# A change to a kernel

A Trainium2 kernel in raw Bass. Each change is traced through the code before it is run; then its result is given, and at the end why.

## The inputs

From the reference program:

~~~python
D_MODEL = 1024
BATCH = 1
SEQ = 256
DEPTH = 1
F32 = jnp.float32
EPS = 1e-6
PLE_DIM = 256
A_HEADS = 8
A_HEAD_DIM = 64
A_WIDTH = A_HEADS * A_HEAD_DIM
MOBA_BLOCK = 256
MOBA_TOPK = 3
MOBA_QCHUNK = 16
SSD_D_INNER = D_MODEL
SSD_HEAD_DIM = 64
SSD_HEADS = SSD_D_INNER // SSD_HEAD_DIM
SSD_GROUPS = 2
SSD_D_STATE = 128
SSD_CONV = 4
SSD_CHUNK = 256
SSD_CONV_DIM = SSD_D_INNER + 2 * SSD_GROUPS * SSD_D_STATE
MOE_GROUPS = 4
MOE_EXPERTS_PER_GROUP = 4
MOE_EXPERTS = MOE_GROUPS * MOE_EXPERTS_PER_GROUP
MOE_TOPK = 2
MOE_D_FF = 512
OFF_Q = 0
OFF_K = OFF_Q + A_WIDTH
OFF_V = OFF_K + A_WIDTH
OFF_Z = OFF_V + A_WIDTH
OFF_XBC = OFF_Z + SSD_D_INNER
OFF_DT = OFF_XBC + SSD_CONV_DIM
OFF_GA = OFF_DT + SSD_HEADS
OFF_GB = OFF_GA + D_MODEL
IN_DIM = OFF_GB + D_MODEL
HEAD_DIM = 64
QBLOCK = 128
EPS_2 = 1e-5
SWA_HEADS = 8
SWA_KV_HEADS = 2
SWA_WINDOW = 128
DIFF_HEADS = 4
NSA_HEADS = 8
NSA_KV_HEADS = 2
CMP_BLOCK = 32
CMP_STRIDE = 16
CMP_HIDDEN = 256
SEL_BLOCK = 64
SEL_TOPN = 16
def setup_inputs(seed=0):
    out = dict(first_inputs(seed))
    for name, value in second_inputs(seed + 1).items():
        if name != "x":
            out[name + "_2"] = value
    return out
def setup_inputs(seed=0):
    import zlib
    import numpy as np
    out = dict(_drawn_inputs(seed))
    spreads = {}
    factors = {'d_skip': 3.87,
     'ssd_norm_g': 2.725,
     'b_rg': 64.0,
     'b_re': 7.096,
     'b_in_2': 4.597,
     'sinks_2': 6.363,
     'diff_lambda_2': 5.271,
     'diff_subln_g_2': 2.838,
     'cmp_pos_2': 8.0,
     'cmp_b1_2': 40.077,
     'cmp_b2_2': 31.769,
     'router_b_2': 5.079,
     'exp_b1_2': 8.0,
     'exp_b2_2': 8.0,
     'ffn_norm_g': 3.987}
    for name, (base, spread) in spreads.items():
        noise = np.random.default_rng([zlib.crc32(name.encode()), seed]).standard_normal(out[name].shape)
        drawn = base * np.exp(spread * noise) if base else spread * noise
        out[name] = jnp.asarray(drawn.astype(out[name].dtype))
    for name, factor in factors.items():
        out[name] = (out[name] * factor).astype(out[name].dtype)
    return out
~~~

## The kernel

This version passes the check below. Parts that the changes do not touch are left out, as marked.

~~~python
from contextlib import ExitStack
import numpy as np
P = 128
T = 256
NT = T // P
D = 1024
KD = D // P
RING = 6
PASS = 4
SLOT = 4096
BIG = 1e30
R_BIG = 12484
# ... lines 13 to 16 left out
def build(nc, a):
# ... lines 18 to 25 left out
    NE1, NE2 = 16, 32
    ctx = ExitStack()
    with ctx:
        sems = {}
        def sem(name):
            if name not in sems:
                sems[name] = ctx.enter_context(nc.semaphore(name))
            return sems[name]
        def sb(name, cols, dt=F32, parts=P):
            return ctx.enter_context(nc.sbuf_tensor(name, [parts, cols], dt))[:, :]
        ring = sb("ring", RING * SLOT)
        X = sb("x_resid", NT * D).rearrange("p (t n) -> p t n", t=NT)
# ... lines 38 to 43 stand in the diff
        PT = r_at.rearrange("p (b m q) -> p b m q", b=2, m=8)
        AT = r_at.rearrange("p (k t) -> p k t", k=KD)
        ident = sb("ident", P)
        DM = sb("dist_causal", 512).rearrange("p (t k) -> p t k", t=2)
        DMW = sb("dist_window", 512).rearrange("p (t k) -> p t k", t=2)
        r_u = sb("r_u", 2048)
# ... lines 50 to 55 left out
        iota = sb("iota", P)
        io32 = iota[:, 0:32]
        ones = sb("ones", 256)
        VT = sb("vec_T", P)
# ... lines 60 to 65 stand in the diff
        lamv = sb("lambda_b", 256)
        sub_g = sb("subln_b", P)
        cb2 = sb("cmp_b2_b", 64)
# ... lines 69 to 71 left out
        wr1 = r_wr1[:, 0:KD * 20].rearrange("p (k n) -> p k n", k=KD)
# ... lines 73 to 81 left out
        sizes = sb("sizes", 34, mybir.dt.int32)
        r_big = sb("r_big", R_BIG)
# ... lines 84 to 110 left out
        HID = take(2048).rearrange("p (b n) -> p b n", b=2)
        GS = take(1024)
        SG = take(1024)
        US = take(1024)
        ACC = take(2048).rearrange("p (t n) -> p t n", t=2)
        b1q = r_big[:, 0:1024].rearrange("p (b n) -> p b n", b=2)
        HIDT = r_big[:, 1024:3072].rearrange("p (b n) -> p b n", b=2)
        HIDF = HID.rearrange("p b n -> p (b n)")
        HTF = HIDT.rearrange("p b n -> p (b n)")
        GSG = r_big[:, 7168:9216]
        lgT = r_big[:, 2048:2304]
        pick = r_big[:, 3072:3584].rearrange("p (b t s) -> p b t s", b=2, t=NT)
        tri = r_big[:, 3072:3584].rearrange("p (t k) -> p t k", t=NT)
        pickT = r_big[:, 3584:3840]
        YS = r_at[:, 0:1024]
        XG = r_at[:, 1024:2048].rearrange("p (k s) -> p k s", k=KD)
# ... lines 127 to 156 left out
        G12 = sb("mod_gates", 2048).rearrange("p (g n) -> p g n", g=2)
        mod_sum = G12[:, 1].rearrange("p (b n) -> p b n", b=2)
# ... lines 159 to 165 stand in the diff
            return w[r0:r0 + nk * P, c0:c0 + n].rearrange("(t p) n -> p t n", p=P)
        items, item_at = [], {}
# ... lines 168 to 172 left out
        for m, (nm, c0) in zip(mods_early[0:6], (("k", W1["k"]), ("v", W1["v"]), ("z0", W1["z"]), ("z1", W1["z"] + 512),
                                                 ("x0", W1["xbc"]), ("x1", W1["xbc"] + 512))):
# ... lines 175 to 203 left out
        for nm, c0, n in (("qa", W2["qa"], 512), ("kva", W2["kva"], 256), ("qb", W2["qb"], 512), ("kb", W2["kb"], 512),
                          ("vb", W2["vb"], 512), ("qc", W2["qc"], 512), ("kvc", W2["kvc"], 256),
                          ("kvs", W2["kvc"] + 256, 256), ("kvw", W2["kvw"], 256)):
# ... lines 207 to 235 left out
        n_s1 = len(seq)
# ... lines 237 to 255 left out
        base_pd2 = len(seq) + 3 * n1_exp
        PD = sem("products_done")
        pair_free = [sem("pair0_free"), sem("pair1_free")]
        gate_free, up_free = sem("gate_psum_free"), sem("up_psum_free")
        slot_loaded = [sem(f"slot{i}_loaded") for i in range(RING)]
        def pair(name):
            return ps[steps[name] % 2]
# ... lines 263 to 267 left out
        def add_maps(kind, tag, w=64):
# ... lines 269 to 300 left out
        def fill_range(c, part):
            at = 4 * (c - n_att1 - 1) + 2 * part
# ... lines 303 to 327 left out
        in_grp = rt_s[:, 194:202].rearrange("p (t n) -> p t n", t=NT)
# ... lines 329 to 335 stand in the diff
        def size_of(eng, e):
# ... lines 337 to 346 stand in the diff
                    with eng.If(size == c):
                        body(w)
        def smallest_first(eng, size, body):
            with eng.If(size == 0):
                body(H4)
            with eng.Else():
                with eng.If(size == 1):
                    body(H2)
                with eng.Else():
                    with eng.If(size == 2):
                        body(P)
                    with eng.Else():
                        body(T)
        @block.sync
        def _(sp):
            loads = {}
            def load(dst, src, s="vectors_loaded"):
                loads[s] = loads.get(s, 0) + 1
                sp.dma_start(dst, src).then_inc(sem(s), 16)
            def ring_load(j, ap, nk, n, wait):
                if wait is not None:
                    sp.wait_ge(PD, wait)
# ... lines 369 to 391 left out
            load(vr2[0:32, :], a["cmp_pos_2"][0].rearrange("j (l r) d -> (j l) (r d)", r=2))
            load(vr2[32:40, :], a["c_2"][0].rearrange("(r n) -> r n", n=P))
            for j in range(RING):
# ... lines 395 to 402 stand in the diff
            for half in range(2):
                load(cb2T[64 * half:64 * half + 64, :], a["cmp_b2_2"][0, 0].rearrange("(n o) -> n o", o=1), "small_loaded")
            for dst, src in ((dtb, a["dt_bias"][0]), (alog, a["a_log"][0]), (dsk, a["d_skip"][0]),
# ... lines 406 to 420 left out
            wd = a["w_down"][0].rearrange("e f d -> (e f) d")
# ... lines 422 to 428 stand in the diff
            def pair1(i, wait_of):
                for k in range(6):
                    expert1((j + k) % RING, k % 3, 2 * i + k // 3, wait_of(k))
# ... lines 432 to 436 left out
            sp.wait_ge(sem("h2_ready"), 1)
# ... lines 438 to 455 left out
            def expert2(slot, part, e, wait):
                sp.wait_ge(PD, wait)
                if part < 4:
                    src, nk = w1e[bass.ds(e * D + 2 * P * part, 2 * P), :], 2
                else:
                    src, nk = w2e[bass.ds(e * D + 512 * (part - 4), 512), :], 4
                dst = ring[:, slot * SLOT:(slot + 1) * SLOT].rearrange("p (t n) -> p t n", t=nk)
                sp.dma_start(dst, src.rearrange("(t p) n -> p t n", p=P)).then_inc(slot_loaded[slot], 16)
            j = base_exp2
            b1e = a["exp_b1_2"][0].rearrange("e (q n) -> (e q) n", q=4)
            def pair2(i, wait_of, first=False):
                for k in range(12):
                    if k % 6 == 0 and not first:
                        sp.wait_ge(PD, wait_of(k))
                        sp.dma_start(b1q[0:97:32, k // 6], b1e[bass.ds(8 * i + 4 * (k // 6), 4), :])\
                            .then_inc(sem(f"b1_loaded{k // 6}"), 16)
                    expert2((j + k) % RING, k % 6, 2 * i + k // 6, wait_of(k))
# ... lines 473 to 482 left out
            def link(ins):
                cnt[0] += 1
                ins.then_inc(sem("pool_step"), 1)
                pool.wait_ge(sem("pool_step"), cnt[0])
# ... lines 487 to 516 left out
        def _(act):
            s = nc.scalar
            cnt = {}
            def link(ins, name="act_step"):
                cnt[name] = cnt.get(name, 0) + 1
                ins.then_inc(sem(name), 1)
                act.wait_ge(sem(name), cnt[name])
            def products(name):
                act.wait_ge(PD, done_value(name))
            def freed(ins, name):
                ins.then_inc(pair_free[steps[name] % 2], 1)
                act.wait_ge(pair_free[steps[name] % 2], steps[name] // 2 + 1)
# ... lines 529 to 542 left out
            def attention(c0, c1):
                for c in range(c0, c1):
# ... lines 545 to 557 left out
                    rows = 15 if kind == "cmp" else P
# ... lines 559 to 562 left out
            def table(func):
# ... lines 564 to 587 left out
            act.wait_ge(sem("small_loaded"), 16 * n_small)
# ... lines 589 to 607 left out
            act.wait_ge(PD, done_value("wo1"))
# ... lines 609 to 617 left out
            def rows_of(b, e):
                got = ps[b - 1].rearrange("p (k s) -> p k s", k=KD)
                def body(w):
                    n = min(w, P)
                    act.wait_ge(sem(f"gathered{b}"), e + 1)
                    s.copy(XG[:, :, 0:n], got[:, :, 0:n]).then_inc(sem(f"xg_ready{b}"), 1)
                return body
            def turned(b, half, e, w):
                act.wait_ge(sem(f"hidden_turned{b}"), b * e + (half + 1))
                s.copy(HIDT[:, half, 0:4 * w], ps[2 - b][:, 0:4 * w]).then_inc(sem(f"hiddenT_ready{b}"), 1)
            def hidden_T2(e, w):
                act.wait_ge(sem("hidden_turned2"), e + 1)
                n = min(8 * w, 1024)
                ins = s.copy(HTF[:, 0:n], ps[0][:, 0:n])
# ... lines 632 to 659 stand in the diff
                products(f"pg{h}")
# ... lines 661 to 670 left out
            for nm, dst in (("ka", ka), ("ksl", ksl), ("kwn", kwn)):
                products(nm)
                src = pair(nm)[:, 0:256]
# ... lines 674 to 739 left out
            act.dma_start(YS[0:32, :], a["exp_b2_2"][0]).then_inc(sem("b2_loaded"), 16)
# ... lines 741 to 748 left out
            with looped(act, 0, NE2) as e:
                size = size_of(act, e)
                def body(w):
                    rows, n = (H2, 512) if w == H4 else (P, 512) if w == H2 else (P, 1024)
                    if w == T:
                        act.wait_ge(sem("up_times_gate"), e + 1)
                        ins = s.activation(GSG, GSG, ACT.Sigmoid, scale=1.702)
                    else:
                        act.wait_ge(sem("gate_limited"), e + 1)
                        ins = s.activation(SG[0:rows, 0:n], GS[0:rows, 0:n], ACT.Sigmoid, scale=1.702)
# ... lines 759 to 765 stand in the diff
            rms(X, 1, "rms_ready", scr=XN[:, 0])
        @block.vector
        def _(dve):
            v = nc.vector
            cnt = {}
            def link(ins, name="dve_step"):
                cnt[name] = cnt.get(name, 0) + 1
                ins.then_inc(sem(name), 1)
                dve.wait_ge(sem(name), cnt[name])
            def flag(name):
                cnt[name] = cnt.get(name, 0) + 1
                dve.sem_inc(sem(name), 1)
            def products(name):
                dve.wait_ge(PD, done_value(name))
            def freed(ins, name):
                ins.then_inc(pair_free[steps[name] % 2], 1)
                dve.wait_ge(pair_free[steps[name] % 2], steps[name] // 2 + 1)
# ... lines 783 to 791 left out
            def scaled_T(names, scale, shift, ready):
                for h in range(2):
                    products(names[h])
                    for k in range(4):
                        kk = 4 * h + k
                        src = pair(names[h])[:, 256 * k:256 * k + 256]
                        if shift is None:
                            ins = v.tensor_scalar(XT[:, kk], src, scale[:, kk:kk + 1], None, ALU.mult)
                        else:
                            ins = v.tensor_scalar(XT[:, kk], src, scale[:, kk:kk + 1], shift[:, kk:kk + 1], ALU.mult,
                                                  ALU.add)
                        if k < 3:
                            link(ins)
                    freed(ins, names[h])
                flag(ready)
# ... lines 807 to 836 left out
            def outputs(c):
# ... lines 838 to 916 left out
            dve.wait_ge(sem("small_loaded"), 16 * n_small)
# ... lines 918 to 996 left out
            for h in range(2):
# ... lines 998 to 1001 left out
                if h == 0:
# ... lines 1003 to 1008 stand in the diff
                link(v.memset(comb0[:, :, 0:1], before_all))
# ... lines 1010 to 1013 left out
            link(v.tensor_tensor(out=stackI, in0=ident[:, 0:32], in1=ident[:, 32:64], op=ALU.add))
# ... lines 1015 to 1027 stand in the diff
                products(part)
                freed(v.tensor_copy(lgT, pair(part)[:, 0:256]), part)
# ... lines 1030 to 1039 left out
            def ranks(n, step_name):
                link(v.tensor_scalar(sel_off[:, :, 0:n], sel[:, :, 0:n], 2.0 * T, -(2.0 * T + 1.0), ALU.mult, ALU.add))
# ... lines 1042 to 1053 stand in the diff
            logit_rows("rp1", "rt1")
            freed(v.tensor_tensor(out=lg1, in0=pair("rt1")[:, 0:40].rearrange("p (t n) -> p t n", t=NT),
                                  in1=over(rb1.unsqueeze(1), [P, NT, 20]), op=ALU.add), "rt1")
# ... lines 1057 to 1076 left out
            def weights1():
                dve.wait_ge(sem("route_exped"), 1)
# ... lines 1079 to 1083 left out
                link(v.tensor_tensor(out=w1, in0=w0, in1=exps1[:, :, 4], op=ALU.mult))
                for q, w in enumerate((w0, w1)):
# ... lines 1086 to 1092 stand in the diff
            def start_experts(b):
                picks(b, 0, 0)
# ... lines 1095 to 1097 left out
                dve.sem_inc(sem(f"ys_ready{b}"), 1)
# ... lines 1099 to 1109 left out
            dve.sem_inc(sem("pickT_ready1"), 1)
            dve.sem_inc(sem("sg_free"), 1)
            with looped(dve, 0, n1_exp // 2) as i:
                for k in range(2):
                    e = 2 * i + k
                    dve.wait_ge(PD, 3 * e + (n_s1 + 1))
                    picks(1, e + 1, 1 - k)
                    dve.wait_ge(PD, 3 * e + (n_s1 + 2))
# ... lines 1118 to 1126 stand in the diff
                    dve.wait_ge(sem("outputs_added1"), e + 1)
            add_outputs(1, n1_exp, X)
            dve.wait_ge(sem("outputs_added1"), n1_exp + 1)
            flag("moe1_added")
            for h in range(2):
                products(f"pp{h}")
# ... lines 1133 to 1138 left out
            dve.wait_ge(sem("p_loaded"), 16 * n_p)
# ... lines 1140 to 1153 left out
            for j in range(2):
                for h in range(2):
                    for r in range(2):
                        src = kraw[64 * h:64 * h + 64, j]
# ... lines 1158 to 1178 left out
            def merge2(b, h):
                products(f"y{b}{h}")
                gate = gates2[b, h]
# ... lines 1182 to 1207 left out
            for b in (2, 1):
                for h in range(2):
# ... lines 1210 to 1220 stand in the diff
                freed(v.tensor_tensor(out=halves(MRG, h), in0=two(f"no{h}"), in1=g1, op=ALU.mult), f"no{h}")
                link(v.tensor_tensor(out=halves(X, h), in0=halves(X, h), in1=halves(MRG, h), op=ALU.add))
# ... lines 1223 to 1245 left out
            dve.sem_inc(sem("outputs_added2"), 1)
            def hidden2(e, w):
                dve.wait_ge(PD, 6 * e + (base_pd2 + 4))
                if w == T:
# ... lines 1250 to 1254 left out
                    gate, up, sig, out = GSG, HIDF, GSG, HIDF
                else:
                    rows, n = (H2, 512) if w == H4 else (P, 512) if w == H2 else (P, 1024)
                    gate, up, sig, out = [x[0:rows, 0:n] for x in (GS, US, SG, HIDF)]
                    g_in, u_in = {H4: (ps[0][0:H2, 0:512], ps[0][H2:P, 0:512]), H2: (ps[0][:, 0:512], ps[0][:, 512:1024]),
                                  P: (ps[0], ps[1])}[w]
                    v.tensor_scalar(gate, g_in, 7.0, None, ALU.min).then_inc(sem("gate_limited"), 1)
# ... lines 1262 to 1269 left out
                v.tensor_tensor(out=out, in0=up, in1=sig, op=ALU.mult).then_inc(sem("hidden_ready2"), 1)
            def outputs_of_all(e):
                dve.wait_ge(PD, 6 * e + (base_pd2 + 6))
# ... lines 1273 to 1277 left out
                v.memset(YS, 0.0).then_inc(sem("ys_ready2"), 1)
            with looped(dve, 0, NE2 // 2) as i:
                for k in range(2):
                    e = 2 * i + k
                    dve.wait_ge(PD, 6 * e + (base_pd2 + 1))
                    picks(2, e + 1, 1 - k)
                    def body(w):
                        hidden2(e, w)
                        dve.wait_ge(sem("hidden_ready2"), e + 1)
                        add_outputs(2, e, ACC)
                        if w == T:
                            dve.wait_ge(sem("outputs_added2"), e + 2)
                            outputs_of_all(e)
# ... lines 1291 to 1294 left out
            dve.wait_ge(sem("outputs_added2"), NE2 + 2)
# ... lines 1296 to 1302 left out
        def _(pe):
# ... lines 1304 to 1312 left out
            def slot(j, nk, n=None):
                pe.wait_ge(slot_loaded[j % RING], uses_before(j))
# ... lines 1315 to 1318 left out
            def lin_T(name, w, xT, nct, nk=KD, c0=0, bias=None):
# ... lines 1320 to 1328 left out
                ins.then_inc(PD, 1)
            def lin_N(name, w, xT, n, nk=KD, c0=0, bias=None):
# ... lines 1331 to 1338 left out
                ins.then_inc(PD, 1)
            def transposes(name, src, k0, n=4):
# ... lines 1341 to 1348 stand in the diff
            def fill(c, part):
                for n in fill_range(c, part):
# ... lines 1351 to 1367 left out
            def attention(c0, c1):
# ... lines 1369 to 1379 left out
                for c in range(c0, c1):
# ... lines 1381 to 1385 left out
                    rows = 15 if cmp else P
# ... lines 1387 to 1408 left out
            pe.wait_ge(sem("vectors_loaded"), 16 * n_vec)
# ... lines 1410 to 1436 left out
            pe.wait_ge(sem("small_loaded"), 16 * n_small)
# ... lines 1438 to 1445 left out
            ins.then_inc(PD, 1)
            for k in range(4):
# ... lines 1448 to 1451 left out
                ins.then_inc(PD, 1)
# ... lines 1453 to 1457 left out
            mm(o[:, 16:32], U[:, 1, P:T], da[:, 16:32], start=False, stop=True).then_inc(PD, 1)
            def cum_rows(g):
# ... lines 1460 to 1465 left out
                ins.then_inc(PD, 1)
# ... lines 1467 to 1502 left out
                pe.wait_ge(pair_free[steps[f"mt{h}"] % 2], steps[f"mt{h}"] // 2 + 1)
# ... lines 1504 to 1511 stand in the diff
                for k in range(KD):
                    q = 32 * (k % 4)
                    ins = mm(o[q:q + 32, 0:256], rows[k], XT[:, k], start=(k < 4), stop=(k >= 4))
                ins.then_inc(PD, 1)
            def logits_back(name, turn, n):
# ... lines 1517 to 1520 left out
                ins.then_inc(PD, 1)
            def rows_back(name, t):
# ... lines 1523 to 1525 left out
                ins.then_inc(PD, 1)
            def ranks(n, step_name, turn):
# ... lines 1528 to 1531 left out
                mm(o[:, n:2 * n], tri[:, 1, P:T], sel[:, 1, 0:n], start=True, stop=True).then_inc(PD, 1)
            logits("rp1", [r_wr1[:, 20 * k:20 * k + 32] for k in range(KD)])
            rows_back("hb0", 0)
            logits_back("rt1", 1, 20)
# ... lines 1536 to 1574 stand in the diff
                                for t in range(w // P):
# ... lines 1576 to 1582 stand in the diff
                    return [(ps[0][H4 * q:H4 * q + H4, 0:512], x32, q, H4) for q in range(4)]
                if w == H2:
                    return [(ps[0][H2 * (q % 2):H2 * (q % 2) + H2, 512 * (q // 2):512 * (q // 2) + 512], x64, q, H2)
# ... lines 1586 to 1589 left out
            def up_of_all(e, buf):
# ... lines 1591 to 1593 left out
                pe.sem_inc(sem("whole_expert_begun"), 1)
# ... lines 1595 to 1603 left out
                ins.then_inc(PD, 4)
            def up_slot(j, n, i, size, e, buf):
                pe.wait_ge(slot_loaded[(j + n) % RING], value_of(j + n, i, 6))
                w_ = ring[:, ((j + n) % RING) * SLOT:((j + n) % RING + 1) * SLOT].rearrange("p (t n) -> p t n", t=2)
                def body(w):
                    if w == T:
                        up_of_all(e, buf)
                    else:
# ... lines 1612 to 1636 left out
                        ins.then_inc(PD, 1)
# ... lines 1638 to 1640 left out
            def turn_hidden2(e, size):
                def body(w):
                    if w == T:
                        pe.wait_ge(sem("xg_ready2"), e + 2)
                        for c in range(2 * KD):
                            ins = nc.tensor.transpose(pairs[:, P * c:P * c + P], HIDF[:, P * c:P * c + P], ident)
                    elif w == H4:
                        for c in range(4):
                            ins = nc.tensor.transpose(ps[0][:, H2 * c:H2 * c + H2], HIDF[0:H2, P * c:P * c + P],
                                                      ident[0:H2, 0:H2])
                    else:
                        for c in range(8 * w // P):
                            ins = nc.tensor.transpose(ps[0][:, P * c:P * c + P], HIDF[:, P * c:P * c + P], ident)
                    ins.then_inc(sem("hidden_turned2"), 1)
                in_turn(pe, size, body)
            def down_of_all():
# ... lines 1657 to 1662 left out
                pe.drain().then_inc(PD, 2)
            def down_slot(j, half, i, size):
                pe.wait_ge(slot_loaded[(j + half) % RING], value_of(j + half, i, 6))
                w_ = ring[:, ((j + half) % RING) * SLOT:((j + half) % RING + 1) * SLOT].rearrange("p (t n) -> p t n", t=4)
                def body(w):
                    if w == T:
                        down_of_all()
                        return
                    if w == P:
                        with nc.Fori(0, 2, engines=[pe.engine]) as o_:
                            for f in range(3):
                                at = P * (4 * half + f)
                                mm(pairs[:, bass.ds(o_ * 512 + 2048, 512)], HTF[:, at:at + P],
                                   W2_all[:, bass.ds(o_ * 512 + D * (4 * half + f), 512)],
                                   start=(half == 0 and f == 0), stop=False)
                        at = P * (4 * half + 3)
                        for o_ in range(2):
                            ins = mm(ps[2][:, 512 * o_:512 * o_ + 512], HTF[:, at:at + P],
                                     w_[:, 3, 512 * o_:512 * o_ + 512], start=False, stop=(half == 1))
                        ins.then_inc(PD, 1)
                        return
                    for o_ in range(2):
                        for f in range(4):
                            per = w // H4
                            x = f // per
                            at = 2 * w * f + w * half
                            ins = mm(ps[2][w * x:w * x + w, 512 * o_:512 * o_ + 512], HTF[:, at:at + w],
                                     w_[:, f, 512 * o_:512 * o_ + 512], start=(half == 0 and f % per == 0),
                                     stop=(half == 1 and (f + 1) % per == 0))
                    ins.then_inc(PD, 1)
                in_turn(pe, size, body, (H4, H2, P, T) if half else (H4, H2, P))
            def gather1(e, buf):
# ... lines 1695 to 1699 left out
                ins.then_inc(sem("gathered1"), 1)
# ... lines 1701 to 1707 left out
            def scatter1(e, size):
                pe.wait_ge(sem("ys_ready1"), e + 1)
                def body(w):
                    if w == T:
                        pe.drain().then_inc(sem("scattered1"), 1)
# ... lines 1713 to 1724 stand in the diff
                for t in range(NT):
                    for h in range(2):
# ... lines 1727 to 1755 stand in the diff
                gather1(e + 1, 1 - buf)
# ... lines 1757 to 1763 stand in the diff
                pe.wait_ge(sem("xg_ready2"), e + 1)
                for n in range(4):
                    up_slot(j, n, i, size, e, buf)
# ... lines 1767 to 1772 left out
                pe.wait_ge(sem("hiddenT_ready2"), e + 1)
# ... lines 1774 to 1780 stand in the diff
                    i, par = divmod(e, PASS)
                    expert1(i, par, j0 + 3 * par, e, size_of(pe, e), size_of(pe, e - 1))
                pe.wait_ge(sem("pickT_ready1"), n + 1)
# ... lines 1784 to 1795 left out
            pe.wait_ge(sem("p_loaded"), 16 * n_p)
# ... lines 1797 to 1802 left out
            for i in mods_late:
# ... lines 1804 to 1813 left out
                ins.then_inc(PD, 1)
# ... lines 1815 to 1864 left out
            def gate(b, h):
                lin_N(f"g{b}{h}", slot(J[f"gm{b}{h}"], KD), XT, 512, bias=seg(9 + 2 * b + h))
# ... lines 1867 to 1930 left out
~~~

## The check

Each version is built for the chip and then run in the instruction-level simulator with its race detector on. The run must end, and the outputs must be finite and agree with the reference within bounds. A version can fail by a data race, a semaphore race, a deadlock, NaN or inf, wrong values, a read of memory that it has not written, or a refusal by the build. The simulator fills memory that was never written with NaN and refuses most reads of bytes that still belong to an earlier tile.

## Change 1, to the kernel above

~~~diff
--- before.py
+++ after.py
@@ -38,6 +38,7 @@
         XT = sb("x_T", KD * T).rearrange("p (k t) -> p k t", k=KD)
         r_mix = sb("r_mix", 2048)
         XN = r_mix.rearrange("p (t n) -> p t n", t=NT)
+        XN_by_rows = r_mix.rearrange("p (t q k) -> p t k q", t=NT, k=KD)
         SC = r_mix.rearrange("p (b h k) -> p b h k", b=2, h=4)
         MRG = XN
         r_at = sb("r_at", 2048)
@@ -60,6 +61,7 @@
         VT2 = sb("vec_T2", 40)
         modT = sb("mod_T", 32)
         eps = sb("eps", 2)
+        gain1 = sb("ffn_gain", KD)
         dtb, alog, dsk = sb("dt_bias_b", 16), sb("a_log_b", 16), sb("d_skip_b", 16)
         rb1, rb2 = sb("router_bias1", 20), sb("router_bias2", 32)
         snk, nsnk = sb("sinks_b", 8), sb("neg_sinks_b", 8)
@@ -159,7 +161,7 @@
         gate_sum = r_at[:, 0:1024].rearrange("p (b n) -> p b n", b=2)
         growA = G12[:, 0]
         growF = r_u[:, 0:1024]
-        slots_of = r_u[:, 1024:1536]
+        slot_table = {1: r_big[:, 2304:2816], 2: r_u[:, 1024:1536]}
         pairs = ctx.enter_context(nc.psum_tensor("pairs", [P, 4096], F32))[:, :]
         ps = [pairs[:, 1024 * i:1024 * i + 1024] for i in range(4)]
         def blk(w, r0, nk, c0, n):
@@ -329,7 +331,7 @@
         wts1 = rt_s[:, 202:208].rearrange("p (n t) -> p n t", t=NT)
         lg2 = rt_s[:, 128:192].rearrange("p (t n) -> p t n", t=NT)
         sum2 = rt_s[:, 192:194]
-        n_vec, n_small, n_p = 11, 19, 20
+        n_vec, n_small, n_p = 11, 20, 20
         block = ctx.enter_context(nc.Block())
         H2 = P // 2
         H4 = P // 4
@@ -337,10 +339,6 @@
             return eng.value_load(sizes[0:1, bass.ds(e + 1, 1)], min_val=0, max_val=3)
         def looped(eng, start, end):
             return nc.Fori(start, end, engines=[eng.engine], hint_back_edge=True)
-        def by_size(eng, size, body):
-            for c, w in enumerate((H2, P, T)):
-                with eng.If(size == c):
-                    body(w)
         def in_turn(eng, size, body, widths=(32, 64, 128, 256)):
             for c, w in enumerate((H4, H2, P, T)):
                 if w in widths:
@@ -395,8 +393,9 @@
                 ap, nk, n = front1[j]
                 ring_load(j, ap, nk, n, None)
             load(wdt[:, :, :], blk(w_in, 0, KD, W1["dt"], 16), "small_loaded")
-            load(wr1[:, :, 0:4], blk(a["w_rg"][0], 0, KD, 0, 4), "small_loaded")
-            load(wr1[:, :, 4:20], blk(a["w_re"][0], 0, KD, 0, 16), "small_loaded")
+            load(wr1[:, :, 0:4], a["w_rg"][0].rearrange("(p t) n -> p t n", p=P), "small_loaded")
+            load(wr1[:, :, 4:20], a["w_re"][0].rearrange("(p t) n -> p t n", p=P), "small_loaded")
+            load(gain1, a["ffn_norm_g"][0].rearrange("(p t) -> p t", p=P), "small_loaded")
             load(wr2[:, :, :], blk(a["router_w_2"][0], 0, KD, 0, 32), "small_loaded")
             for j in range(2):
                 load(cw2[:, j], blk(a["cmp_w2_2"][0, j], 0, 2, 0, 64), "small_loaded")
@@ -422,7 +421,8 @@
             def expert1(slot, kind, e, wait):
                 w, nk, n = ((wg, KD, 512), (wu, KD, 512), (wd, 4, 1024))[kind]
                 sp.wait_ge(PD, wait)
-                src = w[bass.ds(e * (nk * P), nk * P), :].rearrange("(t p) n -> p t n", p=P)
+                rows = w[bass.ds(e * (nk * P), nk * P), :]
+                src = rows.rearrange("(t p) n -> p t n" if kind == 2 else "(p t) n -> p t n", p=P)
                 dst = ring[:, slot * SLOT:(slot + 1) * SLOT].rearrange("p (t n) -> p t n", t=nk)
                 sp.dma_start(dst, src).then_inc(slot_loaded[slot], 16)
             j = n_front1
@@ -632,28 +632,32 @@
                 if w == T:
                     ins = s.copy(HTF[:, 1024:2048], ps[1])
                 ins.then_inc(sem("hiddenT_ready2"), 1)
-            def outputs_and_picks(b, e, w, pd_down):
-                n = 512 if b == 1 and w == H2 else 1024
+            def outputs_out(b, e, w, pd_down):
+                n = 512 if b == 1 and w <= H2 else 1024
                 if b == 1 or w != T:
                     act.wait_ge(PD, pd_down)
                     s.copy(YS[:, 0:n], ps[2][:, 0:n]).then_inc(sem(f"ys_ready{b}"), 1)
+            def picks_out(b, e):
                 act.wait_ge(sem(f"pick_turned{b}"), e + 1)
                 s.copy(pickT, ps[1][:, 0:256]).then_inc(sem(f"pickT_ready{b}"), 1)
-            act.wait_ge(sem("gathered1"), 1)
-            by_size(act, size_of(act, 0), rows_of(1, 0))
+            smallest_first(act, size_of(act, 0), rows_of(1, 0))
             with looped(act, 0, n1_exp) as e:
                 size, size_next = size_of(act, e), size_of(act, e + 1)
-                def body(w):
+                def gate(w):
                     act.wait_ge(PD, 3 * e + (n_s1 + 1))
                     act.wait_ge(sem("sg_free"), e + 1)
-                    s.activation(SG[:, 0:4 * w], ps[0][:, 0:4 * w], ACT.Silu).then_inc(gate_free, 1)
+                    if w == H4:
+                        ins = s.activation(SG[0:H2, 0:256], ps[0][H2:P, 0:256], ACT.Silu)
+                    else:
+                        ins = s.activation(SG[:, 0:4 * w], ps[0][:, 0:4 * w], ACT.Silu)
+                    ins.then_inc(gate_free, 1)
                     turned(1, 0, e, w)
-                    by_size(act, size_next, rows_of(1, e + 1))
-                    outputs_and_picks(1, e, w, 3 * e + (n_s1 + 3))
-                by_size(act, size, body)
-            for h in range(2):
-                products(f"p{h}")
-                freed(s.copy(XT[:, 4 * h:4 * h + 4], pair(f"p{h}")), f"p{h}")
+                def outputs(w):
+                    outputs_out(1, e, w, 3 * e + (n_s1 + 3))
+                smallest_first(act, size, gate)
+                smallest_first(act, size_next, rows_of(1, e + 1))
+                smallest_first(act, size, outputs)
+                picks_out(1, e)
             products("ptr")
             freed(s.copy(pT, pair("ptr")[:, 0:512]), "ptr")
             for h in range(2):
@@ -759,7 +763,8 @@
                     ins.then_inc(sem("sig_ready"), 1)
                     rows_of(2, e + 1)(P)
                     hidden_T2(e, w)
-                    outputs_and_picks(2, e, w, 6 * e + (base_pd2 + 6))
+                    outputs_out(2, e, w, 6 * e + (base_pd2 + 6))
+                    picks_out(2, e)
                 smallest_first(act, size, body)
             table(ACT.Sqrt)
             act.wait_ge(sem("moe2_added"), 1)
@@ -1003,6 +1008,12 @@
                     mod_added(6)
                     mod_added(7)
                     mod_scale(24, 24)
+            def slots_of_sizes(table):
+                for c, w in enumerate((H4, H2)):
+                    link(v.tensor_copy(table[:, P * c:P * c + P].rearrange("p (q s) -> p q s", s=w),
+                                       iota[:, 0:w].unsqueeze(1).broadcast_to([P, P // w, w])))
+                link(v.tensor_copy(table[:, 2 * P:4 * P].rearrange("p (q s) -> p q s", s=P),
+                                   iota.unsqueeze(1).broadcast_to([P, 2, P])))
             def routing_ahead(n, before_all):
                 link(v.memset(rank[:, :, 32:33], -1.0))
                 link(v.memset(rank[:, :, n:n + 1], -1.0))
@@ -1015,13 +1026,14 @@
             for q in range(2, 4):
                 link(v.tensor_tensor(out=stackI, in0=stackI, in1=ident[:, 32 * q:32 * q + 32], op=ALU.add))
             routing_ahead(n1_exp, 0.0)
+            slots_of_sizes(slot_table[1])
             for h in range(2):
                 products(f"wo{h}")
                 freed(v.tensor_tensor(out=halves(X, h), in0=two(f"wo{h}"), in1=halves(X, h), op=ALU.add), f"wo{h}")
             flag("resid_ready")
             scale_rows(XN, src=X)
             flag("h2n_ready")
-            scaled_T(("ht0", "ht1"), VT[:, 8:16], None, "h2_ready")
+            scaled_T(("ht0", "ht1"), gain1, None, "h2_ready")
             def over(x, shape):
                 return x.broadcast_to(shape)
             def logit_rows(part, name):
@@ -1042,12 +1054,9 @@
                 products(step_name)
                 cum = pair(step_name)[:, 0:2 * n].rearrange("p (t e) -> p t e", t=NT)
                 some = rt_s[0:1, 194:194 + n] if n == NE2 else rt_s[0:1, 210:210 + n]
-                if n == NE2:
-                    link(v.tensor_scalar(some, cum[0:1, 0], float(P // 4), None, ALU.is_gt))
-                    link(v.scalar_tensor_tensor(out=some, in0=cum[0:1, 0], scalar=float(P // 2), in1=some,
-                                                op0=ALU.is_gt, op1=ALU.add))
-                else:
-                    link(v.tensor_scalar(some, cum[0:1, 0], float(P // 2), None, ALU.is_gt))
+                link(v.tensor_scalar(some, cum[0:1, 0], float(P // 4), None, ALU.is_gt))
+                link(v.scalar_tensor_tensor(out=some, in0=cum[0:1, 0], scalar=float(P // 2), in1=some,
+                                            op0=ALU.is_gt, op1=ALU.add))
                 link(v.scalar_tensor_tensor(out=sizes[0:1, 1:n + 1], in0=cum[0:1, 0], scalar=float(P), in1=some,
                                             op0=ALU.is_gt, op1=ALU.add))
                 freed(v.tensor_tensor(out=rank[:, :, 0:n], in0=cum, in1=sel_off[:, :, 0:n], op=ALU.add), step_name)
@@ -1086,7 +1095,7 @@
                     link(v.tensor_tensor(out=one[q], in0=one[q], in1=over(w.unsqueeze(2), [P, NT, 16]), op=ALU.mult))
                 link(v.tensor_tensor(out=comb[:, :, 0:16], in0=one[0], in1=one[1], op=ALU.add))
             def picks(b, e, buf):
-                slots = iota if b == 1 else slots_of[:, bass.ds(size_of(dve, e) * P, P)]
+                slots = slot_table[b][:, bass.ds(size_of(dve, e) * P, P)]
                 for t in range(NT):
                     ins = v.tensor_scalar(pick[:, buf, t], slots, rank[:, t, bass.ds(e, 1)], None, ALU.is_equal)
                 ins.then_inc(sem(f"picked{b}"), 1)
@@ -1118,9 +1127,13 @@
                     dve.wait_ge(gate_free, e + 1)
                     def body(w):
                         n = 4 * w
-                        v.tensor_tensor(out=HID[:, 0, 0:n], in0=ps[1][:, 0:n], in1=SG[:, 0:n], op=ALU.mult)\
-                            .then_inc(sem("hidden_ready1"), 1)
-                    by_size(dve, size_of(dve, e), body)
+                        if w == H4:
+                            ins = v.tensor_tensor(out=HID[0:H2, 0, 0:256], in0=ps[0][0:H2, 0:256], in1=SG[0:H2, 0:256],
+                                                  op=ALU.mult)
+                        else:
+                            ins = v.tensor_tensor(out=HID[:, 0, 0:n], in0=ps[1][:, 0:n], in1=SG[:, 0:n], op=ALU.mult)
+                        ins.then_inc(sem("hidden_ready1"), 1)
+                    smallest_first(dve, size_of(dve, e), body)
                     dve.wait_ge(sem("hidden_ready1"), e + 1)
                     dve.sem_inc(sem("sg_free"), 1)
                     add_outputs(1, e, X)
@@ -1210,11 +1223,7 @@
                     merge2(b, h)
             routing_ahead(NE2, 1.0)
             link(v.memset(ACC, 0.0))
-            for c, w in enumerate((H4, H2)):
-                link(v.tensor_copy(slots_of[:, P * c:P * c + P].rearrange("p (q s) -> p q s", s=w),
-                                   iota[:, 0:w].unsqueeze(1).broadcast_to([P, P // w, w])))
-            link(v.tensor_copy(slots_of[:, 2 * P:4 * P].rearrange("p (q s) -> p q s", s=P),
-                               iota.unsqueeze(1).broadcast_to([P, 2, P])))
+            slots_of_sizes(slot_table[2])
             for h in range(2):
                 products(f"no{h}")
                 g1 = G12[:, 0, 512 * h:512 * h + 512].unsqueeze(1).broadcast_to([P, 2, 512])
@@ -1341,8 +1350,8 @@
                 out = begin(name).rearrange("p (c t) -> p c t", t=T)
                 for k in range(n):
                     for t in range(NT):
-                        ins = nc.tensor.transpose(out[:, k, P * t:P * t + P], src[:, t, P * (k0 + k):P * (k0 + k) + P],
-                                                  ident)
+                        cols = src[:, t, k0 + k] if len(src.shape) == 4 else src[:, t, P * (k0 + k):P * (k0 + k) + P]
+                        ins = nc.tensor.transpose(out[:, k, P * t:P * t + P], cols, ident)
                 ins.then_inc(PD, 1)
             def seg(s_, off=0):
                 return 32 * (s_ % 4), 512 * (s_ // 4) + off
@@ -1504,8 +1513,8 @@
             for h in range(2):
                 lin_N(f"wo{h}", slot(I[f"wo{h}"], KD), AT1, 512)
             pe.wait_ge(sem("h2n_ready"), 1)
-            transposes("ht0", XN, 0)
-            transposes("ht1", XN, 4)
+            transposes("ht0", XN_by_rows, 0)
+            transposes("ht1", XN_by_rows, 4)
             pe.wait_ge(sem("h2_ready"), 1)
             def logits(part, rows):
                 o = begin(part)
@@ -1536,39 +1545,56 @@
             rows_back("hb1", 1)
             ranks(n1_exp, "rk1", 1)
             all_free("rk1")
-            def half_up(j, load_value, dst, size):
+            def slot1(j, nk):
+                return ring[:, (j % RING) * SLOT:(j % RING + 1) * SLOT].rearrange("p (t n) -> p t n", t=nk)
+            def half_up(j, load_value, e, size, up):
                 pe.wait_ge(slot_loaded[j % RING], load_value)
-                w_ = ring[:, (j % RING) * SLOT:(j % RING + 1) * SLOT].rearrange("p (t n) -> p t n", t=KD)
+                w_, dst = slot1(j, KD), ps[1 if up else 0]
                 def body(w):
-                    if w == H2:
-                        parts = [(dst[H2 * h:H2 * h + H2, 0:256], lambda k: XG[:, k, 0:H2], 256 * h, 256)
+                    if up and w != H4:
+                        pe.wait_ge(sem("pickT_ready1"), e + 1)
+                    if w == H4:
+                        both = (w_, slot1(j - 1, KD))
+                        parts = [(ps[0][H4 * q:H4 * q + H4, 0:256], lambda k: XG[:, k, 0:H4], both[q // 2], 256 * (q % 2), 256)
+                                 for q in range(4)]
+                    elif w == H2:
+                        parts = [(dst[H2 * h:H2 * h + H2, 0:256], lambda k: XG[:, k, 0:H2], w_, 256 * h, 256)
                                  for h in range(2)]
                     elif w == P:
-                        parts = [(dst[:, 0:512], lambda k: XG[:, k], 0, 512)]
+                        parts = [(dst[:, 0:512], lambda k: XG[:, k], w_, 0, 512)]
                     else:
-                        parts = [(dst[:, 512 * t:512 * t + 512], lambda k, t=t: XT[:, k, P * t:P * t + P], 0, 512)
+                        parts = [(dst[:, 512 * t:512 * t + 512], lambda k, t=t: XT[:, k, P * t:P * t + P], w_, 0, 512)
                                  for t in range(NT)]
                     for k in range(KD):
-                        for out, stat, c0, n in parts:
-                            ins = mm(out, stat(k), w_[:, k, c0:c0 + n], start=(k == 0), stop=(k == KD - 1))
-                    ins.then_inc(PD, 1)
-                by_size(pe, size, body)
+                        for out, stat, rows, c0, n in parts:
+                            ins = mm(out, stat(k), rows[:, k, c0:c0 + n], start=(k == 0), stop=(k == KD - 1))
+                    ins.then_inc(PD, 2 if w == H4 else 1)
+                in_turn(pe, size, body, (H4, H2, P, T) if up else (H2, P, T))
             def turn_hidden(size):
                 src = HID[:, 0]
                 def body(w):
-                    for c in range(4 * w // P):
-                        ins = nc.tensor.transpose(ps[1][:, P * c:P * c + P], src[:, P * c:P * c + P], ident)
+                    if w == H4:
+                        for c in range(2):
+                            ins = nc.tensor.transpose(ps[1][:, H2 * c:H2 * c + H2], src[0:H2, P * c:P * c + P],
+                                                      ident[0:H2, 0:H2])
+                    else:
+                        for c in range(4 * w // P):
+                            ins = nc.tensor.transpose(ps[1][:, P * c:P * c + P], src[:, P * c:P * c + P], ident)
                     ins.then_inc(sem("hidden_turned1"), 1)
-                by_size(pe, size, body)
+                in_turn(pe, size, body)
             def half_down(j, load_value, size):
                 pe.wait_ge(slot_loaded[j % RING], load_value)
-                w_ = ring[:, (j % RING) * SLOT:(j % RING + 1) * SLOT].rearrange("p (t n) -> p t n", t=4)
+                w_ = slot1(j, 4)
                 def body(w):
-                    for f in range(4):
+                    for f in (0, 2, 1, 3) if w == H4 else range(4):
                         beg, end = f == 0, f == 3
                         for h in range(2):
                             cols = w_[:, f, 512 * h:512 * h + 512]
-                            if w == H2:
+                            if w == H4:
+                                at, to = H2 * (f % 2) + H4 * (f // 2), H2 * h + H4 * (f // 2)
+                                ins = mm(ps[2][to:to + H4, 0:512], HTF[:, at:at + H4], cols, start=(f % 2 == 0),
+                                         stop=(f % 2 == 1))
+                            elif w == H2:
                                 at = P * (f % 2) + H2 * (f // 2)
                                 ins = mm(ps[2][H2 * h:H2 * h + H2, 0:512], HTF[:, at:at + H2], cols, start=beg, stop=end)
                             else:
@@ -1576,7 +1602,7 @@
                                     ins = mm(ps[2 + t][:, 512 * h:512 * h + 512],
                                              HTF[:, 512 * t + P * f:512 * t + P * f + P], cols, start=beg, stop=end)
                     ins.then_inc(PD, 1)
-                by_size(pe, size, body)
+                in_turn(pe, size, body)
             def up_parts(w):
                 x32, x64, x128 = [lambda k, n=n: XG[:, k, 0:n] for n in (H4, H2, P)]
                 if w == H4:
@@ -1713,12 +1739,12 @@
                         return
                     for t in range(NT):
                         for h in range(2):
-                            r = slice(H2 * h, H2 * h + H2) if w == H2 else slice(0, P)
-                            y = YS[r, 0:512] if w == H2 else YS[:, 512 * h:512 * h + 512]
+                            r = slice(H2 * h, H2 * h + H2) if w <= H2 else slice(0, P)
+                            y = YS[r, 0:512] if w <= H2 else YS[:, 512 * h:512 * h + 512]
                             ins = mm(ps[2 + t][:, 512 * h:512 * h + 512], pickT[r, P * t:P * t + P], y, start=True,
                                      stop=True)
                     ins.then_inc(sem("scattered1"), 1)
-                by_size(pe, size, body)
+                in_turn(pe, size, body)
             def scatter2(e):
                 pe.wait_ge(sem("ys_ready2"), e + 1)
                 pe.wait_ge(sem("pickT_ready2"), e + 1)
@@ -1727,29 +1753,18 @@
                         ins = mm(ps[2 + t][:, 512 * h:512 * h + 512], pickT[:, P * t:P * t + P],
                                  YS[:, 512 * h:512 * h + 512], start=True, stop=True)
                 ins.then_inc(sem("scattered2"), 1)
-            def turn_picks1(buf, size):
-                def body(w):
-                    for t in range(NT):
-                        o = ps[1][:, P * t:P * t + P]
-                        if w == H2:
-                            for h in range(2):
-                                ins = mm(o[H2 * h:H2 * h + H2, :], pick[:, buf, t, 0:H2], ident, start=True, stop=True)
-                        else:
-                            ins = nc.tensor.transpose(o, pick[:, buf, t], ident)
-                    ins.then_inc(sem("pick_turned1"), 1)
-                by_size(pe, size, body)
-            def turn_picks2(buf):
+            def turn_picks(b, buf):
                 for t in range(NT):
                     ins = nc.tensor.transpose(ps[1][:, P * t:P * t + P], pick[:, buf, t], ident)
-                ins.then_inc(sem("pick_turned2"), 1)
+                ins.then_inc(sem(f"pick_turned{b}"), 1)
             def value_of(j, i, nk):
                 return 16 * (PASS * nk // RING) * i + uses_before(j)
             def expert1(i, par, j, e, size, size_before):
                 buf = par % 2
                 pe.wait_ge(sem("xg_ready1"), e + 1)
-                half_up(j, value_of(j, i, 3), ps[0], size)
+                half_up(j, value_of(j, i, 3), e, size, False)
+                half_up(j + 1, value_of(j + 1, i, 3), e, size, True)
                 pe.wait_ge(sem("pickT_ready1"), e + 1)
-                half_up(j + 1, value_of(j + 1, i, 3), ps[1], size)
                 scatter1(e, size_before)
                 pe.wait_ge(sem("hidden_ready1"), e + 1)
                 turn_hidden(size)
@@ -1757,7 +1772,7 @@
                 pe.wait_ge(sem("outputs_added1"), e + 1)
                 pe.wait_ge(sem("hiddenT_ready1"), e + 1)
                 half_down(j + 2, value_of(j + 2, i, 3), size)
-                turn_picks1(buf, size)
+                turn_picks(1, buf)
             def expert2(i, par, j, e, size):
                 buf = par % 2
                 pe.wait_ge(sem(f"b1_loaded{buf}"), 16 * (PASS // 2) * i + 16 * (par // 2) + 16)
@@ -1774,7 +1789,7 @@
                 for half in range(2):
                     down_slot(j + 4, half, i, size)
                 pe.wait_ge(sem("xg_ready2"), e + 2)
-                turn_picks2(buf)
+                turn_picks(2, buf)
             def experts1(j0, n):
                 gather1(0, 0)
                 for e in range(n):
~~~

### Trace

1. Hunks in order.
- `XN_by_rows` is a strided view of `r_mix`. `gain1` is a new [128, 8] SBUF tensor.
- `slot_table` gives path 1 `r_big[:, 2304:2816]` and keeps `r_u` for path 2.
- `n_small` goes from 19 to 20. `by_size` is deleted.
- `wr1`, `gain1`, and expert gate and up weights load as `(p t)`.
- Scalar engine: `outputs_and_picks` is split, the expert loop becomes gate/rows/outputs/picks, and the `p0`/`p1` loop is deleted.
- Vector engine: `slots_of_sizes`, four sizes for both paths, `picks` by table, and a 32-wide hidden product.
- PE: strided transposes for `ht0`/`ht1`, 32-wide branches in `half_up`, `turn_hidden`, `half_down`, `scatter1`, and a common `turn_picks`.

2. Load count. One extra load signals `small_loaded`, the `gain1` line, and `n_small` rises by one. All three printed waits use `16 * n_small`, so the count balances, and `gain1` is written before its read in `scaled_T`. Growth is 8 fp32 columns, 32 bytes per partition.

3. Do features still match weights? `"p (t q k) -> p t k q"` sends column 8q+k to [k][q]. A transpose of `src[:, t, k0 + k]` puts feature 8q+k on partition q of `XT[:, k]`. `(p t)` puts weight row 8p+t on partition p, tile t, and `gain1` uses the same order. The router and the size-T expert agree. `XG` comes through `rows_back` and `gather1`, whose bodies are left out; nothing printed contradicts their taking the order from `XT`. `w_down` keeps `(t p)` because kind 2 is separate, and its contraction is over d_ff. The transposes' input steps 8 elements along the free dimension only, with partitions still from dim 0.

4. Sizes. For counts 20, 50, 100, 200 the three compares give 0, 1, 2, 3. `size_of` allows 0 to 3. `slot_table` blocks are 0: iota mod 32, 1: iota mod 64, 2 and 3: iota. That matches (H4, H2, P, T).

5. PD at 32 wide. The gate call of `half_up` has widths (H2, P, T), so at H4 it only waits on its slot. The up call then gives `then_inc(PD, 2)`. With `half_down` giving 1, the total is 3 per expert, as 3e + n_s1 + 3 needs. For e=0 the scalar engine's gate wait n_s1+1 and the vector engine's n_s1+2 are met together.

6. Data at 32 wide. `both = (w_, slot1(j - 1, KD))`, so up lands on partitions 0-63 of `ps[0]` and gate on 64-127, with quadrant 32a holding d_ff 256a to 256a+255. Gate is read by the scalar engine and signals `gate_free`; the vector engine waits for that before reading `ps[0][0:H2]`. So the two readers of this bank do not overlap. The product reads one PSUM input and one SBUF input.
Transposed column 64c+32a+s holds d_ff 256a+128c+p. In `half_down`, f = 2a+c gives `at` = 64c+32a, which is right. Outputs sit at partition 64h+32a. `start` applies at f = 0 and 2, `stop` at f = 1 and 3, one group per quadrant for each h and a, so one group's start clears only its own quadrant. `scatter1` contracts 64 rows, summing both a parts through the repeated slots. It closes arithmetically.

7. `ps[1]` reuse. In the wider widths the up product writes `ps[1]`, and `pe.wait_ge(sem("pickT_ready1"), e + 1)` comes first. At H4 up goes to `ps[0]`, and the same wait follows before `turn_hidden` writes `ps[1]`. The old ordering survives.

8. Scalar engine loop order. For each e: gate, `turned`, next rows, outputs, picks. PE's matching order is `turn_hidden`, `gather1(e + 1)`, `half_down`, `turn_picks`. No cycle shows. Moving picks out of the branch keeps one `pickT_ready1` increment per trip.

9. `slot_table[1]` occupies 2304-2815 of `r_big`. `lgT` ends at 2304, `pick` and `tri` begin at 3072, and path 1 uses `HTF[:, 0:1024]`, columns 1024-2047. These do not collide. Whether attention data from lines 84 to 110 is still live when the table is written cannot be read, as those lines are left out.

10. The deleted loop. Removed is
`products(f"p{h}")` and `freed(s.copy(XT[:, 4 * h:4 * h + 4], pair(f"p{h}")), f"p{h}")`.
Is this copy re-added anywhere? The next added lines are `def outputs`, three `smallest_first` calls and `picks_out(1, e)`, then `products("ptr")`. No later hunk names `p0` or `p1`. The wait, the copy and two `pair_free` increments are gone.

11. Do the steps `p0` and `p1` still exist? The old code evaluated `done_value("p0")` and `steps["p0"]`, so both names are in the sequence, and no hunk edits `seq` or the PE lines following `experts1`. PE's own issue of them is in left-out, unaltered lines.
`freed` makes the accounting visible: each step adds one to `pair_free[steps[name] % 2]`, and its issuer waits for `steps[name] // 2 + 1`, the number of steps on that parity up to it. Suppose `p0` has step number 2m: the pair stands at m before it and should reach m+1. Now it stays at m. The next step on that parity, 2m+2, raises it to m+1 while its `freed` waits for m+2.

12. Who stalls? After the experts the scalar engine goes to `products("ptr")` and `freed(..., "ptr")`, then `pg0` and `pg1`; the vector engine has `pp0` and `pp1`. All use the same threshold, so a later step on a short parity can never satisfy its wait unless a missing increment arrives, and none is left to give it. If PE's left-out `begin` waits for the pair too, PE stops sooner, which is the same result. `XT` would also hold the old MoE input for the PLE gate, but no output forms first.

13. Weighing. The 32-wide path is consistent in printed lines; the early write into `r_big` is only a possible hazard, with its deciding lines unseen. The lost `pair_free` increments are certain on every schedule. The forecast is that the first MoE completes and the run then stops for ever around `p0`, `p1` and `ptr`.

Verdict before the run: it deadlocks (chance of passing: 5 in 100).

### Result

The version failed with a data race.

~~~text
RaceCondition: Single-core race (core 0)
WRITE(sizes) without proper synchronization with prior op READ(sizes) which is Activation_sequencer instruction #106, but this WRITE is only synchronized with Activation_sequencer instructions through #101.
Prior Instruction I-649 : ACT TensorLoad wait:S[route_exped]>=1 out=[R[Activation_tmp_load_sizes_648]] in=[dt.int32@sizes_set+1:[[34, 1], [1, 1]]] 
Current Instruction I-1865 : DVE TensorScalarPtr wait:S[dve_step]>=172 out=[dt.int32@sizes_set+1:[[34, 1], [1, 16]]] in=[dt.float32@pairs_set+1024:[[4096, 1], [1, 16]], 128, dt.float32@route_set+210:[[228, 1], [1, 16]]] op0=AluOpType.is_gt reverse0=False op1=AluOpType.add reverse1=False apply_transpose=False is_tensor_scalar_addr=False is_scalar_tensor_tensor=True is_tensor_tensor_scan=False negate_second_output=False  update:S[dve_step]++1
~~~

## Trying a fix

The current instruction is the DVE write in `ranks`: scalar 128, `out=sizes[0:1, 1:n+1]` with n = 16. The prior one is an ACT TensorLoad of `sizes` at column 1, which is `size_of(act, 0)`. Its only printed wait is `route_exped` >= 1. DVE is ordered after ACT only through #101, while the load is #106, so neither orders the other and ACT can branch on a size not yet computed. The change deleted `act.wait_ge(sem("gathered1"), 1)` ahead of this load. The wait in `rows_of` comes inside the branch, after the read. The repair must put the load after `ranks`; gathering follows `picks`, which follow the ranks, so the old wait supplies that. Steps 10 to 12 also rightly find the deleted `p0`/`p1` copies and their `pair_free` increments missing; they are restored too.

~~~diff
--- before.py
+++ after.py
@@ -641,4 +641,5 @@
                 act.wait_ge(sem(f"pick_turned{b}"), e + 1)
                 s.copy(pickT, ps[1][:, 0:256]).then_inc(sem(f"pickT_ready{b}"), 1)
+            act.wait_ge(sem("gathered1"), 1)
             smallest_first(act, size_of(act, 0), rows_of(1, 0))
             with looped(act, 0, n1_exp) as e:
@@ -659,4 +660,7 @@
                 smallest_first(act, size, outputs)
                 picks_out(1, e)
+            for h in range(2):
+                products(f"p{h}")
+                freed(s.copy(XT[:, 4 * h:4 * h + 4], pair(f"p{h}")), f"p{h}")
             products("ptr")
             freed(s.copy(pT, pair("ptr")[:, 0:512]), "ptr")
~~~

The first `gathered1` increment needs the first picks, which DVE makes after `ranks`, so the ACT load now reads a finished size. Waiting again for count 1 inside `rows_of` adds no increment and no cycle. The restored loop returns both `pair_free` increments and refills `XT`, as in the passing version. The remaining risk is in the 32-wide expert path and in `slot_table[1]`, whose neighbours in `r_big` are partly left out; the arithmetic of the printed lines holds. Chance of passing: 88 in 100.

The patched version passed the check.

The run confirms that the two hunks together pass, though it was not on a chip. The restored `gathered1` wait cures the race, and the race detector reports nothing further. That the first `gathered1` increment needs the picks rests on the left-out body of `gather1`, and that the first picks follow `ranks` rests on left-out calls of the vector engine, so both are only likely. The restored `p0`/`p1` loop was not tested alone. The load is held back as before the change, and nothing the change set out to do is given up.

## Why change 1 failed

The rule is the message's: conflicting accesses need synchronization. The Trainium skill's architecture overview says that engines run in parallel, synchronize only through semaphores, and that unsynced access to the same memory is a real hazard. Before the change, the `gathered1` wait ahead of the load protected it. A chip could load a stale size, branch wrongly and copy the wrong width into `XG`. That harm is inferred from the code, not run.

The trace in hindsight. Step 8 stopped short: what it says of the loop holds, but it walked "gate, `turned`, next rows, outputs, picks" and did not visit the line above the loop. Steps 1 and 10 listed what was removed but missed `-            act.wait_ge(sem("gathered1"), 1)`. The same wait in `rows_of` could make it look redundant. Asking who wrote `sizes` before that load, and which semaphore says so, would have shown the race.

Step 13's forecast that "the first MoE completes" fell with it: the race is met first.

The second fault, in steps 10 to 12, stands in the code: with two `freed` calls gone, later steps on those parities likely stall. That hang was not run, because the race stopped the check earlier. The patched version puts the loop back, and no run tested that hunk alone. Step 6, on the 32-wide layout, holds on recount.

To carry over. When a change moves or deletes a wait before a branch chosen by a value loaded from memory, check that the load itself is still ordered after the write of that value. A wait for something that does not itself follow that write, as for `route_exped` here, does not give that order, and a wait inside the branch body comes too late.
